# A change to a kernel

A Trainium2 kernel in Tile. Each change is traced through the code before it is run; then its result is given, and at the end why.

## The inputs

From the reference program:

~~~python
D_MODEL = 1024
BATCH = 1
SEQ = 512
DEPTH = 2
DEC_BATCH = 8
DEC_SEQ = 16
PAST_LEN = 256
CHUNK = 64
N_PREV_CHUNKS = 8
WINDOW = N_PREV_CHUNKS * CHUNK
BAND = (N_PREV_CHUNKS + 1) * CHUNK
N_HEADS = 8
HEAD_DIM = 64
ATTN_W = N_HEADS * HEAD_DIM
CONV_W = 512
CONV_K = 3
REL_CLIP = 128
N_REL = 2 * REL_CLIP + 1
D_FF = 2816
EPS = 1e-6
NEG_INF = -1e30
IN_COLS = 3 * CONV_W + 3 * ATTN_W + 2 * D_MODEL
kernel_name = "hybrid_shortconv_chunkband_macaron_step"
_drawn_inputs = setup_inputs
def setup_inputs(seed: int = 0) -> dict:
    key = jax.random.key(seed)
    ks = jax.random.split(key, 24)
    f32 = jnp.float32
    kv_rows = min(WINDOW, PAST_LEN)
    def nrm(k, shape, scale):
        return jax.random.normal(k, shape, f32) * scale
    def gain(k, shape):
        return 1.0 + 0.02 * jax.random.normal(k, shape, f32)
    return {
        "x_prompt": nrm(ks[0], (BATCH, SEQ, D_MODEL), 1.0),
        "x_sample": nrm(ks[1], (DEC_BATCH, DEC_SEQ, D_MODEL), 1.0),
        "cache_k": nrm(ks[2], (DEPTH, DEC_BATCH, kv_rows, N_HEADS, HEAD_DIM), 1.0),
        "cache_v": nrm(ks[3], (DEPTH, DEC_BATCH, kv_rows, N_HEADS, HEAD_DIM), 1.0),
        "state_conv": nrm(ks[4], (DEPTH, DEC_BATCH, CONV_K - 1, CONV_W), 1.0),
        "norm_ffn1": gain(ks[5], (DEPTH, D_MODEL)),
        "w_ffn1_gu": nrm(ks[6], (DEPTH, D_MODEL, 2 * D_FF), D_MODEL ** -0.5),
        "w_ffn1_down": nrm(ks[7], (DEPTH, D_FF, D_MODEL), D_FF ** -0.5),
        "norm_mix": gain(ks[8], (DEPTH, D_MODEL)),
        "w_in": nrm(ks[9], (DEPTH, D_MODEL, IN_COLS), D_MODEL ** -0.5),
        "b_gate": nrm(ks[10], (DEPTH, 2 * D_MODEL), 0.02),
        "w_conv": nrm(ks[11], (DEPTH, CONV_K, CONV_W), CONV_K ** -0.5),
        "rel_bias": nrm(ks[12], (DEPTH, N_HEADS, N_REL), 0.1),
        "w_conv_out": nrm(ks[13], (DEPTH, CONV_W, D_MODEL), CONV_W ** -0.5),
        "w_attn_out": nrm(ks[14], (DEPTH, ATTN_W, D_MODEL), ATTN_W ** -0.5),
        "w_o": nrm(ks[15], (DEPTH, D_MODEL, D_MODEL), D_MODEL ** -0.5),
        "norm_ffn2": gain(ks[16], (DEPTH, D_MODEL)),
        "w_ffn2_gu": nrm(ks[17], (DEPTH, D_MODEL, 2 * D_FF), D_MODEL ** -0.5),
        "w_ffn2_down": nrm(ks[18], (DEPTH, D_FF, D_MODEL), D_FF ** -0.5),
        "norm_final": gain(ks[19], (D_MODEL,)),
    }
def setup_inputs(seed=0):
    import zlib
    import numpy as np
    out = dict(_drawn_inputs(seed))
    spreads = {}
    factors = {'norm_ffn1': 3.304,
     'b_gate': 29.241,
     'rel_bias': 20.466,
     'norm_ffn2': 5.412,
     'norm_final': 8.049}
    for name, (base, spread) in spreads.items():
        noise = np.random.default_rng([zlib.crc32(name.encode()), seed]).standard_normal(out[name].shape)
        drawn = base * np.exp(spread * noise) if base else spread * noise
        out[name] = __import__('jax').numpy.asarray(drawn.astype(out[name].dtype))
    for name, factor in factors.items():
        out[name] = (out[name] * factor).astype(out[name].dtype)
    return out
~~~

## The kernel

This version passes the check below. Parts that the changes do not touch are left out, as marked.

~~~python
from contextlib import ExitStack
import numpy as np
import concourse.bass as bass
import concourse.tile as tile
from concourse import mybir
from concourse._compat import with_exitstack
from concourse.masks import make_identity
F32 = mybir.dt.float32
F32R = mybir.dt.float32r
AF = mybir.ActivationFunctionType
ALU = mybir.AluOpType
PSUM = bass.MemoryType.PSUM
P = 128
# ... lines 14 to 17 left out
NB = 8
TS = 16
T = SEQ + NB * TS
HT = T // 2
# ... lines 22 to 27 left out
KT = D // P
FT = FF // P
FH = FT // 2
CT = CW // P
# ... lines 32 to 37 left out
NP = KT // 2
# ... lines 39 to 42 left out
GROUPS = (T - FEAT) // P
# ... lines 44 to 51 left out
XT4, XN6, XT7, X21, X22, X11, XT5 = range(7)
# ... lines 53 to 59 left out
    at = 0
# ... lines 61 to 65 left out
    at, n = chunk_at(name, j)
    return n == 4 and at + n < FT
def ffn_order(name):
    chunks, plain = FFNS[name]
    out, held, j0 = [], [], 0
    for n in chunks:
        ms = list(range(KT)) if held else []
        step = max(2, -(-KT // n))
        for j in range(j0, j0 + n):
            out.append(("std" if j < plain else "gu", j))
            if ms and by_seven(name, held[0]):
                for _ in range((ROWS if n > 2 else (1, 1)).count(j - j0)):
                    out.append(("rows", (ms[:4], held)))
                    ms = ms[4:]
            elif ms:
                out.append(("down", [(m, held) for m in ms[:step]]))
                ms = ms[step:]
        held = list(range(j0, j0 + n))
# ... lines 84 to 87 left out
def mixer_order():
    mix = lambda *rows: ("mix", rows)
# ... lines 90 to 99 left out
def stages():
    out, done = [], []
    def end(kind):
# ... lines 103 to 107 left out
        held = 0
# ... lines 109 to 130 left out
        held = 0
        for what, _ in mixer_order():
# ... lines 133 to 143 left out
def two(ps):
    return ps[:, :, :HT]
def halves(t):
    return t.rearrange("p (a b) -> p a b", a=2)
@with_exitstack
def trunk(ctx: ExitStack, tc: tile.TileContext, xin, wst, small, pbias, samplebias, kcache, vcache, gfin,
          yout, yrows, ko, vo, co):
    nc = tc.nc
    PE, DVE, ACT, POOL, SP = nc.tensor, nc.vector, nc.scalar, nc.gpsimd, nc.sync
    cp = ctx.enter_context(tc.tile_pool(name="cp", bufs=1))
    xp = ctx.enter_context(tc.tile_pool(name="xp", bufs=1))
    hp = ctx.enter_context(tc.tile_pool(name="hp", bufs=KT))
    wp = ctx.enter_context(tc.tile_pool(name="wp", bufs=3))
    tp = ctx.enter_context(tc.tile_pool(name="tp", bufs=4))
    sp = ctx.enter_context(tc.tile_pool(name="sp", bufs=2))
    ps = ExitStack()
    banks = {}
    def layout(name, pairs):
        ps.close()
        banks.clear()
        for tag, n in (("acc", 2 * pairs), ("pr", 4 - 4 * pairs), ("att", 4)):
            if n:
                banks[tag] = ps.enter_context(
                    tc.tile_pool(name=f"{tag}{name}", bufs=n, space=PSUM, reuse_waits="tile"))
    ORDERED = {mybir.EngineType.PE, mybir.EngineType.DVE, mybir.EngineType.Activation}
    def acc(name):
        return banks["acc"].tile([P, 2, 512], F32, tag="acc", name=name)
# ... lines 171 to 175 left out
        return tp.tile([P, UW], F32, tag="t", name=name)[:, :T]
    def split(hi, lo, src):
        ACT.copy(hi, src)
        DVE.tensor_tensor(out=lo, in0=src, in1=hi.bitcast(F32), op=ALU.subtract)
# ... lines 180 to 188 left out
    inner, at = set(), 0
# ... lines 190 to 199 left out
    lent, lean, at = {}, set(), 0
    for name, (_, units) in zip([f"{k}{l}" for l in range(L) for k in "amb"], stages()):
# ... lines 202 to 220 left out
                raw = pool[0].tile([P, CH], F32, tag="raw", name=f"raw{n}", bufs=1)
            else:
                raw = wp.tile([P, CH], F32, tag="raw", name=f"raw{n}", bufs=3)
# ... lines 224 to 226 left out
    def add(out, a, b, op=ALU.add):
        DVE.tensor_tensor(out=out, in0=a, in1=b, op=op)
# ... lines 229 to 281 left out
        hi = wp.tile([P, CH], F32R, tag="whi", name=f"whi{i}", bufs=3)
        lo = wp.tile([P, CH], F32R, tag="wlo", name=f"wlo{i}", bufs=3)
# ... lines 284 to 290 left out
    def flush():
        for lo, src, hi in pending:
            DVE.tensor_tensor(out=lo, in0=src, in1=hi.bitcast(F32), op=ALU.subtract)
        pending.clear()
    used = [0]
    def slab(hold=False):
# ... lines 297 to 315 left out
    hold = [False]
    class Tiles:
# ... lines 318 to 320 left out
        def take(self):
            if self.at == self.n:
                self.cur, (kind, _, width) = slab(hold[0])
                assert kind == "plain"
                self.at, self.n = 0, width // P
            j = self.at
            self.at += 1
            return tuple(c[:, j * P : (j + 1) * P] for c in self.cur)
    tiles = Tiles()
# ... lines 330 to 332 left out
        ACT.activation(two(ps), halves(x[m]), AF.Copy, scale=scale)
    def multiply(ps, ws, xs, first, last, seeded=False):
        (wh, wl), (xh, xl) = ws, xs
        for j, (w, x) in enumerate(((wh, xh), (wh, xl), (wl, xh))):
            for a in range(2):
                PE.matmul(ps[:, a, :HT], w, x[a] if isinstance(x, tuple) else x[:, a * HT : (a + 1) * HT],
                          start=first and j == 0 and not seeded, stop=last and j == 2,
                          skip_group_check=seeded)
    def steps(ps, ops, at=(), seeded=False):
# ... lines 342 to 347 left out
    def product(ps, ops, at=(), seeded=False):
        for _ in steps(ps, ops, at, seeded):
            pass
# ... lines 351 to 376 left out
            raws.append(wp.tile([P, CH], F32, tag="raw", name="raw0", bufs=3))
# ... lines 378 to 406 left out
    class Stats:
# ... lines 408 to 432 left out
        def rows(ps, turned):
            for i in range(2):
                q = slice(i * HP, (i + 1) * HP)
                PE.matmul(ps[i], ones[q].to_broadcast([HP, P]), turned[q, : ps[i].shape[1]], start=True, stop=True)
# ... lines 437 to 443 left out
        DVE.tensor_tensor(out=halves(out), in0=two(ps), in1=halves(rr), op=ALU.mult)
    class Expand(Stats):
# ... lines 446 to 453 left out
        def final(self, m, square=True, late=False):
# ... lines 455 to 465 left out
            end = m == KT - 1
# ... lines 467 to 469 left out
            B = E[:, 0:3:2] if not odd else halves(tmp(f"xb{n}")) if late else O[:, 3:5]
# ... lines 471 to 483 left out
            else:
# ... lines 485 to 494 left out
                def rest():
                    ACT.copy(hi[:, 0:3], O[:, 0:3])
                    self.late.append((lo[:, 0:3], O[:, 0:3], hi[:, 0:3]))
                    if end:
                        self.flush()
# ... lines 500 to 506 left out
        def plain(self, m):
# ... lines 508 to 510 left out
            def low(lo, src, hi):
                DVE.scalar_tensor_tensor(out=lo, in0=src, scalar=g, in1=hi.bitcast(F32),
                                         op0=ALU.mult, op1=ALU.subtract)
# ... lines 514 to 518 left out
            hi, lo = (self.fp.tile([P, 7, HT], F32R, name=f"x{i}{n}", tag=f"x{i}{kp}") for i in ("hi", "lo"))
            self.ops.append((hi, lo))
            if kp % 2 == 0:
                self.side = [hp.tile([P, T], F32R, tag=f"h{i}", name=f"x2{i}{n}") for i in ("hi", "lo")]
# ... lines 523 to 552 left out
        def flush(self):
            for lo, src, hi in self.late:
                DVE.tensor_tensor(out=lo, in0=src, in1=hi.bitcast(F32), op=ALU.subtract)
            self.late.clear()
        def weights(self, m):
            if m == KT - 3:
                source(next(i for i in range(used[0], len(slabs)) if slabs[i][0] == "gu" and slabs[i][2] == 1))
            elif m == KT - 1:
                self.flush()
                ahead()
                flush()
                begin()
# ... lines 565 to 574 left out
        def total(self, ps):
            self.sums([self.ssum], ps)
# ... lines 577 to 585 left out
    def opening(fp, name, goff, n, pairs, tails):
        ACT.copy(early, epst)
        ex = Expand(fp, name, goff)
        h = []
        whi, wlo = (wp.tile([P, CH], F32R, tag=f"w{t}", name=f"w{t}0", bufs=3) for t in ("hi", "lo"))
# ... lines 591 to 619 left out
        def begun():
            ex.total(att(f"nps{name}"))
            ex.root()
            ex.diagonal()
        at = {2: {4: begun}, 3: {1: lambda: ex.spread([att(f"nbc{name}_{a}")[:, :HT] for a in range(2)])}}
# ... lines 625 to 661 left out
        ex.rest = None
        return ex
    def seven(n, bank, X, c1, u2, c5, first, second, third, last):
# ... lines 665 to 670 left out
        def weights():
            with tc.high_priority(offset=150):
                return chunk()
# ... lines 674 to 700 left out
    held = []
    def gate_up(fp, n, ex, first, tails, put, j, pair, later, at, halve):
# ... lines 703 to 709 left out
        every, most, end = range(NP), range(NP - 1), range(NP - 1, NP)
        g, u = tmp(f"g{n}"), tmp(f"u{n}")
        t1, t2 = slice(0, HT), slice(HT, T)
# ... lines 713 to 715 left out
        if first:
# ... lines 717 to 749 left out
            s2 = quiet()
# ... lines 751 to 776 left out
        else:
# ... lines 778 to 799 left out
            s2 = slab(True)[0]
# ... lines 801 to 811 left out
        DVE.tensor_tensor(out=g[:, t1], in0=pa, in1=rho[:, t1], op=ALU.mult)
# ... lines 813 to 815 left out
        def tail(weights=True):
# ... lines 817 to 831 left out
            if weights:
                ahead()
        tails.append(tail)
    class Pair:
# ... lines 836 to 838 left out
        def product(self, n, u, g, hi, lo, held=None):
            if self.E is None:
                z = self.E = self.fp.tile([P, 3, HT], F32, name=f"de{n}", tag="even", bufs=1)
                DVE.tensor_tensor(out=z[:, 0:3:2], in0=halves(u), in1=halves(g), op=ALU.mult)
                DVE.tensor_tensor(out=z[:, 1], in0=z[:, 0], in1=z[:, 2], op=ALU.subtract)
                at, kinds = slice(0, 2), (X11, XT5)
            else:
                z = self.O = self.fp.tile([P, 5, HT], F32, name=f"do{n}", tag="odd", bufs=1)
                DVE.tensor_tensor(out=z[:, 3:5], in0=halves(u), in1=halves(g), op=ALU.mult)
                at, kinds = slice(3, 5), (X21, X22)
                self.later.append(self)
                self.work = self.rest()
            flush()
            def parts():
                ACT.copy(halves(hi), z[:, at])
                self.low(halves(lo), halves(hi), z[:, at])
            self.keep(kinds, hi, lo)
            if held is None:
                parts()
            else:
                held.append(parts)
        def even(self, u):
# ... lines 861 to 863 left out
            hi, lo = (hp.tile([P, T], F32R, tag=f"h{i}", name=f"e{i}{n}") for i in ("hi", "lo"))
            add(self.A[:, 0], u[:, :HT], u[:, HT:], ALU.subtract)
            for a, z in enumerate((u[:, :HT], self.A[:, 0])):
                ACT.copy(halves(hi)[:, a], z)
                self.low(halves(lo)[:, a], halves(hi)[:, a], z)
            self.keep((X11, XT5), hi, lo)
        def odd(self, u):
            A, B = self.A, self.B
            hi, lo = (hp.tile([P, T], F32R, tag=f"h{i}", name=f"o{i}{self.name}") for i in ("hi", "lo"))
# ... lines 873 to 876 left out
            self.low(lo, hi, u)
            self.keep((X21, X22), hi, lo)
        def mixed(self):
            hi, lo = (hp.tile([P, T], F32R, tag=f"h{i}", name=f"t{i}{self.name}") for i in ("hi", "lo"))
            ACT.copy(halves(hi), self.B)
            self.low(halves(lo), halves(hi), self.B)
            self.keep((XN6, XT7), hi, lo)
# ... lines 884 to 886 left out
            self.low(lo, hi, self.A[:, 1])
            self.keep((XT4,), hi, lo)
        def low(self, lo, hi, z):
            DVE.tensor_tensor(out=lo, in0=z, in1=hi.bitcast(F32), op=ALU.subtract)
# ... lines 891 to 894 left out
        def rest(self):
            E, O = self.E, self.O
            for o, a, b in ((XN6, E[:, 1], O[:, 4]), (XT4, O[:, XN6], O[:, 3])):
                DVE.scalar_tensor_tensor(out=O[:, o], in0=a, scalar=-1.0, in1=b,
                                         op0=ALU.mult, op1=ALU.subtract)
            DVE.tensor_tensor(out=O[:, XT7], in0=O[:, 4], in1=E[:, 2], op=ALU.subtract)
            yield
            hi, lo = (hp.tile([P, T], F32R, tag=f"h{i}", name=f"t{i}{self.name}") for i in ("hi", "lo"))
            ACT.copy(halves(hi), O[:, 1:3])
            yield
            self.low(halves(lo), halves(hi), O[:, 1:3])
            self.keep((XN6, XT7), hi, lo)
            yield
            hi, lo = (self.fp.tile([P, HT], F32R, tag=f"t4{i}{self.i}", name=f"t4{i}{self.name}", bufs=1)
                      for i in ("hi", "lo"))
            ACT.copy(hi, O[:, 0])
            yield
            self.low(lo, hi, O[:, 0])
            self.keep((XT4,), hi, lo)
            yield
# ... lines 915 to 919 left out
    def down_rows(fp, n, ms, pairs, tails, later):
        A, B = (acc(f"d{i}{n}") for i in "ab")
        a, b = ([z[:, u, :HT] for u in range(2)] for z in (A, B))
        c = [att(f"dc{n}_{u}")[:, :HT] for u in range(2)]
        t1, t2 = slice(0, HT), slice(HT, T)
        second = ms[0] > 0
# ... lines 926 to 940 left out
        def stage(name, ps, scale=0.5):
            z = fp.tile([P, 2, HT], F32, tag="cap", name=f"{name}{n}", bufs=6)
            if ps is A:
                ACT.activation(z, two(A), AF.Copy, scale=scale)
# ... lines 945 to 948 left out
        def send(z, r, cols):
            for u in range(2):
                POOL.dma_start(x[ms[2 * u + r]][:, cols], z[:, u], accum_op=ALU.add)
        def take(ps, r, cols, scale=0.5):
            for u in range(2):
                xs = x[ms[2 * u + r]][:, cols]
                DVE.scalar_tensor_tensor(out=xs, in0=ps[u], scalar=scale, in1=xs, op0=ALU.mult, op1=ALU.add)
# ... lines 956 to 965 left out
        with soon():
            take(b, 0, t1)
# ... lines 968 to 970 left out
        mul(a, s1, 0, XN6, False)
        u2 = stage("u2_", A)
        mul(c, s1, 1, XT5, True)
        c5 = stage("c5_", c, -0.5)
        s2 = slab(True)[0]
        if second:
            tail()
        mul(a, s2, 0, XT7, False)
        with soon():
            take(a, 1, t2, -0.5)
        send(c5, 1, t2)
        flush()
        ahead()
        mul(c, s2, 1, X22, False)
        with soon():
            take(c, 0, t2)
        send(u2, 0, t2)
        s3 = slab(True)[0]
        ahead()
        mul(a, s3, 0, XT4, False)
        take(a, 1, t1, -0.5)
        flush()
    def ffn(name, fp, ex, goff, after, end=False):
# ... lines 994 to 998 left out
        hold[0] = True
        pds = {}
        def begun(name, j, m):
            pds[m] = acc(f"pd{name}_{j}_{m}")
            seed(pds[m], m, 2.0)
        def seeded_down(name, a, js, nxt):
            for m, _ in a:
                end = m == KT - 1
                pd = acc(f"pd{name}_{js[0]}_{m}") if end else pds.pop(m)
                if m == 0:
                    ws = [[tiles.take() for _ in js] for i in range(2)]
                    for p, w, ks in ((pd, ws[0], js[:-1]), (pds[1], ws[1], js[:2]),
                                     (pd, ws[0], js[-1:]), (pds[1], ws[1], js[2:])):
                        for j in ks:
                            multiply(p, w[j - js[0]], act[j], False, j == js[-1], True)
                elif m > 1:
                    product(pd, [act[j] for j in js], seeded=not end)
                if end:
                    DVE.scalar_tensor_tensor(out=halves(x[m]), in0=two(pd), scalar=0.5,
                                             in1=halves(x[m]), op0=ALU.mult, op1=ALU.add)
                    flush()
                    begin()
                else:
                    if m == KT - 3:
                        nxt.weights(m)
                    ACT.activation(halves(x[m]), two(pd), AF.Copy, scale=0.5)
                    if m + 2 < KT - 1:
                        begun(name, js[0], m + 2)
                    flush()
                nxt.final(m, late=m >= KT - 2)
        mode = ExitStack()
        free = max(plain, min(j for j in range(FT) if by_seven(name, j))) + 2
        def order(engines):
            mode.close()
            mode.enter_context(tc.manual_schedule(engines=engines))
        order(ORDERED)
        if plain:
            for i, j in enumerate(range(0, plain, 2)):
                pairs[j] = Pair(fp, f"{name}_{j}", i, later, None)
            ex = opening(fp, name, goff, plain, [pairs[j] for j in range(0, plain, 2)], tails)
        for what, a in ffn_order(name):
            if what == "gu" and a == free:
                order({mybir.EngineType.PE})
            if what == "cut":
                order(ORDERED)
            if what in ("std", "cut"):
                continue
            if what == "gu":
                pair = None
                if by_seven(name, a):
                    i, odd = divmod(a - chunk_at(name, a)[0], 2)
                    if not odd:
                        at = chunk_at(name, a)[0]
                        rows = at and by_seven(name, at - 1)
                        pairs[a] = Pair(fp, f"{name}_{a}", i, later, TURNS[i if rows else i + 2])
                    pair = pairs[a - odd]
                if after is not None and a == FT - 1 and chunks[-1] > 4:
                    for m in range(2):
                        begun(name, last, m)
                gate_up(fp, f"{name}_{a}", ex, a == plain, tails, act.__setitem__, a, pair, later,
                        a - chunk_at(name, a)[0], end and a >= last)
                continue
            if what == "rows":
                ms, js = a
                down_rows(fp, f"{name}_{js[0]}_{ms[0]}", ms, [pairs[j] for j in js[::2]], tails, later)
# ... lines 1064 to 1071 left out
            if end and js[0] == last:
# ... lines 1073 to 1077 left out
            for m, js in a:
                if js[0] == last and m < 2 and first_two:
                    if m == 0:
                        two_pd = [acc(f"pd{name}_{js[0]}_{i}") for i in range(2)]
                        ws = [[tiles.take() for _ in js] for i in range(2)]
                        for ks in (js[:-1], js[-1:]):
                            for p, w in zip(two_pd, ws):
                                for j in ks:
                                    multiply(p, w[j - js[0]], act[j], j == js[0], j == js[-1])
                    pd = two_pd[m]
                else:
                    pd = acc(f"pd{name}_{js[0]}_{m}")
                    product(pd, [act[j] for j in js])
                done = nxt and m == KT - 1
                if nxt:
                    nxt.weights(m)
                DVE.scalar_tensor_tensor(out=halves(x[m]), in0=two(pd), scalar=0.5,
                                         in1=halves(x[m]), op0=ALU.mult, op1=ALU.add)
                if not done:
                    flush()
                if nxt:
                    nxt.final(m)
        hold[0] = False
        if not nxt:
            flush()
        mode.close()
        return nxt
    def mixer(l, after):
        with tc.tile_pool(name=f"yp{l}", bufs=1, reuse_waits="tile") as yp, \
             tc.tile_pool(name=f"op{l}", bufs=1, reuse_waits="tile") as op:
            yas = yp.tile([P, CT, T], F32, name=f"ya{l}")
# ... lines 1109 to 1114 left out
            t1, t2 = slice(0, HT), slice(HT, T)
            cs = st.caps[:, t1], st.caps[:, t2], op.tile([P, HT], F32, name=f"c5{l}")
# ... lines 1117 to 1121 left out
            with tc.tile_pool(name=f"mp{l}", bufs=2, reuse_waits="tile") as mp:
                cn = mp.tile([P, CT, 2 * (1 + NB)], F32, name=f"cn{l}", bufs=1)
                rr2 = mp.tile([P, T], F32, name=f"rr2{l}", bufs=1)
                def pair(n, *given):
                    return seven(f"{l}_{n}", pr, ops.X, *cs, *given)
                def upper(u):
                    return lambda pb: add(u[:, t1], pb, cs[0]), lambda pc: add(u[:, t2], pc, cs[1])
                def lower(g, scale=-1.0):
# ... lines 1130 to 1132 left out
                    def second(pa):
                        add(g[:, t2], pa, cs[2])
                        by(t2, g[:, t2])
# ... lines 1136 to 1145 left out
                def gate_pair(m):
                    u, g = gates[m], gates[m + 1] = tmp(f"g{l}_{m}"), tmp(f"g{l}_{m + 1}")
                    def third():
                        DVE.tensor_tensor(out=u, in0=u, in1=rr, op=ALU.mult)
                    return both(f"g{m}", u, g, third, lambda: None)
                def others():
# ... lines 1152 to 1154 left out
                            yield from conv(l, i, pair, upper, cs[2], rr2, cn, ycs[i])
                        u, g = tmp(f"b{l}_{c}"), tmp(f"b{l}_{c + 1}")
                        def third():
                            DVE.tensor_tensor(out=u, in0=u, in1=rr, op=ALU.mult)
                            DVE.tensor_tensor(out=ycs[c], in0=ycs[c], in1=u, op=ALU.mult)
                        def last():
                            DVE.tensor_tensor(out=ycs[c + 1], in0=ycs[c + 1], in1=g, op=ALU.mult)
                        yield from both(f"b{c}", u, g, third, last)
                    POOL.dma_start(co[l], cn)
                    yield from gate_pair(0)
# ... lines 1165 to 1192 stand in the diff
            self.l, self.h = l, h
            self.ts = [tuple(pool.tile([P, 3, HT], F32R, name=f"t{i}{l}_{kp}") for i in ("hi", "lo"))
                       for kp in range(NP)]
            self.a = [halves(z) for z in first]
            self.b = [halves(second[kp % len(second)]) for kp in range(NP)]
            t1, t2 = slice(0, HT), slice(HT, T)
            of_h = lambda odd, c: lambda kp: tuple(z[:, c] for z in h[2 * kp + odd])
            made = lambda i: lambda kp: tuple(z[:, i] for z in self.ts[kp])
            self.X = {"11": of_h(0, t1), "T5": of_h(0, t2), "21": of_h(1, t1), "22": of_h(1, t2),
                      "N6": made(0), "T7": made(1), "T4": made(2)}
# ... lines 1203 to 1217 left out
        def late(self, kp):
# ... lines 1219 to 1225 left out
    def outputs(l, gp, X, st, cs, ycp, yas, sigmoid, gates):
        rr, t1, t2 = st.rr, slice(0, HT), slice(HT, T)
        spare = [gp.tile([P, 2, T], F32, name=f"mm{l}_{i}") for i in range(2)]
        ycs = [z[:, i] for z in ycp for i in range(2)]
        mm = [spare[i // 2][:, i % 2] for i in range(CT)] + ycs
        stage = [halves(st.caps)] + [gp.tile([P, 2, HT], F32, name=f"rs{l}_{i}") for i in range(2)]
        apart[0] = gp
        lend_one(after_mix[slabs[used[0]][1]])
        X11, X21, X22, XN6, XT5, XT7, XT4 = (X[i] for i in ("11", "21", "22", "N6", "T5", "T7", "T4"))
# ... lines 1235 to 1241 left out
        def gate_pair(m, at):
            n = f"{l}_{m}"
            pa, pb, pc = (att(f"q{i}{n}")[:, :HT] for i in "abc")
            s0 = quiet()
            block(pa, s0, 0, X11, every, True, True)
            ACT.copy(c1, pa)
            due()
            u, g = gates[m], gates[m + 1] = tmp(f"g{n}"), tmp(f"g{n}_1")
            prep(used[0] + 1)
            flush()
            at[0]()
            block(pb, s0, 1, X21, every, True, True)
            add(u[:, t1], pb, c1)
            s1 = slab(True)[0]
            flush()
            block(pa, s1, 0, XN6, every, False, True)
            ACT.copy(u2, pa)
            block(pc, s1, 1, XT5, every, True, True)
            ACT.copy(c5, pc)
            at[1]()
            s2 = slab(True)[0]
            block(pa, s2, 0, XT7, every, False, True)
            add(g[:, t2], pa, c5)
            DVE.tensor_tensor(out=g[:, t2], in0=g[:, t2], in1=rr[:, t2], op=ALU.mult)
            flush()
            ahead()
            at[2]()
            block(pc, s2, 1, X22, every, False, True)
            add(u[:, t2], pc, u2)
            s3 = slab(True)[0]
            DVE.tensor_tensor(out=u, in0=u, in1=rr, op=ALU.mult)
            lates.append(lambda: sigmoid(u, m))
            if m == 2:
                for i in range(2):
                    sigmoid(gates[i], i)
            block(pa, s3, 0, XT4, every, False, True)
            DVE.tensor_tensor(out=g[:, t1], in0=pa, in1=rr[:, t1], op=ALU.mult)
            lates.append(lambda: sigmoid(g, m + 1, -1.0))
            flush()
        def parts(pool, tag, name, src):
            hi, lo = (pool.tile([P, T], F32R, tag=f"{tag}{i}", name=f"{name}{i}") for i in ("hi", "lo"))
            split(hi, lo, src)
            return hi, lo
        def out(m, y, then=None, post=None):
            due()
            py = acc(f"py{l}_{m}")
            product(py, y)
# ... lines 1289 to 1291 left out
            if m < KT:
                DVE.tensor_tensor(out=halves(mm[m]), in0=two(py), in1=halves(g), op=ALU.mult)
            else:
                DVE.tensor_tensor(out=halves(g), in0=two(py), in1=halves(g), op=ALU.mult)
# ... lines 1296 to 1299 left out
        yc, ya = [], []
        mo = [None] * KT
        srcs = [yas[:, c, :] for c in range(CT)]
        x, moves = {}, []
        def take(y, name, cs, srcs):
            for c in cs:
                y.append(parts(gp, f"y{c}", f"{name}{l}_{c}", srcs[c]))
        def take_even(c):
            y = tuple(gp.tile([P, T], F32R, tag=f"y{c}{i}", name=f"ya{l}_{c}{i}") for i in ("hi", "lo"))
            split(*(z[:, t1] for z in y), srcs[c][:, t1])
            ya.append(y)
# ... lines 1311 to 1317 stand in the diff
            z = ycp[i].rearrange("p c (a b) -> p (c a) b", a=2)
            e1, e2, o1, o2 = (z[:, k] for k in range(4))
            add(e1, e1, e2, ALU.subtract)
            add(e2, o2, e2, ALU.subtract)
# ... lines 1322 to 1331 stand in the diff
            yield
            low(lo, e1, hi)
            yield
        za = yas.rearrange("p (i c) (a b) -> p i (c a) b", i=2, a=2)
        def mix(n):
            e1, e2, o1, o2 = (za[:, :, k] for k in range(4))
            if n == 0:
                add(e1, e1, e2, ALU.subtract)
            elif n == 1:
                add(e2, o2, e2, ALU.subtract)
            else:
                minus(*((o2, e1) if n == 2 else (o1, o2)))
# ... lines 1344 to 1351 stand in the diff
                    ACT.copy(hi, z)
        def rest(*ks):
            for k in ks:
                for hi, lo, z in place(k):
                    low(lo, z, hi)
# ... lines 1357 to 1366 stand in the diff
            a, b = ([z[:, u, :HT] for u in range(2)] for z in (A, B))
            c = [att(f"rc{n}_{u}")[:, :HT] for u in range(2)]
            s1, s2, s5 = stage
            def mul(ps, s, half, k, start):
                for u in range(2):
                    for i in range(2):
                        kp = half * NP + 2 * u + i
                        wh, wl = (z[:, kp * P : (kp + 1) * P] for z in s)
                        xh, xl = kind(name, i, k)
                        for j, (w, x_) in enumerate(((wh, xh), (wh, xl), (wl, xh))):
                            PE.matmul(ps[u], w, x_, start=start and i == 0 and j == 0,
                                      stop=i == 1 and j == 2, skip_group_check=True)
            def gated(r, src, t, scale=None):
                for u in range(2):
                    g = gs[2 * r + u][:, t]
                    if scale is None:
                        DVE.tensor_tensor(out=g, in0=src[u], in1=g, op=ALU.mult)
                    else:
                        DVE.scalar_tensor_tensor(out=g, in0=src[u], scalar=scale, in1=g,
                                                 op0=ALU.mult, op1=ALU.mult)
            def moved(r):
                for u in range(2):
                    ACT.copy(mm[ms[2 * r + u]], gs[2 * r + u])
            w = quiet()
            mul(a, w, 0, X11, True)
            ACT.copy(s1, two(A))
# ... lines 1393 to 1395 left out
            if first:
                first()
            mul(b, w, 1, X21, True)
            add(s1, two(B), s1)
            w = slab(True)[0]
            flush()
            mul(a, w, 0, XN6, False)
            ACT.copy(s2, two(A))
            gated(0, [s1[:, u] for u in range(2)], t1)
            if mid:
                mid()
            mul(c, w, 1, XT5, True)
            for u in range(2):
                ACT.copy(s5[:, u], c[u])
            w = slab(True)[0]
            mul(a, w, 0, XT7, False)
# ... lines 1412 to 1425 stand in the diff
            gated(1, a, t1, -1.0)
            if name == "co":
                lates.append(lambda: moved(0))
                moves.append(lambda: moved(1))
            if end:
                flush()
        def total(*ms):
            for m in ms:
                add(mm[m], mm[m], gates[KT + m])
        def begun(*ms):
            for m in ms:
                mo[m] = tuple(hp.tile([P, T], F32R, tag=f"h{i}", name=f"m{l}_{m}{i}") for i in ("hi", "lo"))
        def given(*ms):
            for m in ms:
                split(*mo[m], mm[m])
        none = lambda: None
        def going(*zs):
            return lambda: [next(z) for z in zs]
        gate_pair(2, [none, none, lambda: take(yc, "yc", range(CT), ycs)])
        z = [mixed(i) for i in range(2)]
        room("co")
        out(0, yc, None, going(z[0]))
        out(1, yc, None, going(*z))
        out(2, yc, None, going(*z))
        out(3, yc, None, going(z[1]))
# ... lines 1451 to 1464 stand in the diff
        given(4)
        total(6, 7)
        given(5, 6, 7)
        return mo
    def attention(l, h, norms, stats, ops, mp, yas, ycp, both, others):
        rr = norms.rr
        npair = H // 2
        nt = T // P
        NQ = SEQ // P
        KS = PAST + TS
        bd = mp.tile([P, NB, npair, 2 * TS], F32, name=f"bd{l}", bufs=1)
        POOL.memset(bd, 0.0)
        ks = mp.tile([P, npair, NB * TS], F32, name=f"ks{l}", bufs=1)
        qa, ka = {}, {}
        def qk(p):
# ... lines 1480 to 1487 left out
            def keys():
                POOL.dma_start(ko[l, :, p, :], k)
                POOL.tensor_copy(ks[:, p, :], k[:, SEQ:])
# ... lines 1491 to 1518 left out
        for make, kp in ((ops.early, 0), (ops.early, 1), (ops.early, 2), (ops.late, 0), (ops.early, 3),
                         (ops.late, 1), (ops.late, 2), (ops.late, 3)):
            make(kp)
        for i, _ in enumerate(qk(0)):
# ... lines 1523 to 1527 left out
        weights = {}
        def scores(p):
# ... lines 1530 to 1539 left out
            for rows in ((3,), (1,), (0, 2)):
                pss = [(pr if rows == (1,) else att)(f"pss{l}_{hh}_{rows[0]}") for hh in heads]
                spans, o = [], 0
                for i in rows:
# ... lines 1544 to 1560 left out
        def weigh(hh, s, st):
# ... lines 1562 to 1565 left out
            weights[hh] = s
        order = 0, 1, 3, 2
        width = [P * (NQ - j) for j in range(NQ)]
        at = {j: sum(width[i] for i in order[:n]) for n, j in enumerate(order)}
        turned = {}
        def turn(p, first=None):
# ... lines 1572 to 1575 left out
            def blocks(ps, e, js):
                s = weights[2 * p + e]
# ... lines 1578 to 1582 left out
            def take(copy, e, js, ps):
                n = sum(width[j] for j in js)
                with soon():
                    copy(pt[e][:, at[js[0]] : at[js[0]] + n], ps[:, :n])
            parts = ((0,), (DVE.tensor_copy,) * 2), ((1, 3), (DVE.tensor_copy, ACT.copy))
            if first is not None:
                parts = (((3, 2), (DVE.tensor_copy, ACT.copy)),) if first else (
                    parts[0], ((1,), (ACT.copy, DVE.tensor_copy)))
            for js, copies in parts:
                for e in range(2):
                    ps = (pr if first and not e else att)(f"ptp{l}_{2 * p + e}_{js[0]}")
                    blocks(ps, e, js)
                    take(copies[e], e, js, ps)
            if first is not None:
# ... lines 1597 to 1600 left out
            for e in range(2):
                take(DVE.tensor_copy, e, (2,), ps[:, e * width[2] :])
# ... lines 1603 to 1639 left out
        held = {}
        def sscores(b):
# ... lines 1642 to 1650 left out
            rows = slice(b * TS, (b + 1) * TS)
            vn = mp.tile([P, SEQ], F32, name=f"vn{n}", tag="bias")[:, :AW]
            POOL.memset(vn, 0.0)
            SP.dma_start(vn[:TS], vnew[rows])
            for e, kc in enumerate(kcs):
                POOL.tensor_copy(kc[:, :, PAST:], ks[:, e * npair // 2 : (e + 1) * npair // 2, rows])
# ... lines 1657 to 1729 left out
    def conv(l, c, pair, upper, c5, rr2, cn, y):
        n = f"{l}_{c}"
        t1, t2 = slice(0, HT), slice(HT, T)
# ... lines 1733 to 1736 left out
        first, half = upper(ct)
# ... lines 1738 to 1747 left out
        yield from pair(f"cv{c}", first, lambda pa: add(y[:, t2], pa, c5), third,
# ... lines 1749 to 1759 left out
    class Final:
        def __init__(self):
            self.st = Stats("f")
            self.ssum = pool[0].tile([P, FEAT], F32, tag="ssum", name="fsum", bufs=1)
            self.acc = sp.tile([P, 2 * GROUPS], F32, tag="facc", name="facc", bufs=1)
            self.root = sp.tile([P, 3 * GROUPS], F32, tag="froot", name="froot", bufs=1)
        def all(self, ops):
            ws = [slab(hold[0])[0] for _ in ops]
            flush()
            layout("e", 0)
            self.g = wp.tile([P, D], F32, tag="raw", name="gfin", bufs=3)
# ... lines 1771 to 1773 left out
            self.rows = [[pr(f"prow{i}{h}") for h in range(2)] for i in range(2)]
            self.y = [pool[0].tile([P, D], F32, tag="raw", name="yrow0", bufs=1)]
            self.y += [wp.tile([P, D], F32, tag="raw", name=f"yrow{i}", bufs=3) for i in range(1, GROUPS)]
            for m in range(KT):
                self.product(m, ops, ws)
                self.take(m)
# ... lines 1780 to 1789 left out
            self.half(0, 0, ops, ws)
# ... lines 1791 to 1793 left out
            self.half(0, 1, ops, ws)
            self.square(0, 1)
            st.spread([att(f"nbcf{i}")[:, : FEAT // 2] for i in range(2)], self.ssum, rr)
            self.rows.append([att(f"prow2{h}") for h in range(2)])
# ... lines 1798 to 1801 left out
            self.rest(0)
            for k in range(1, 4):
                self.out(k, rr)
            self.half(1, 0, ops, ws)
# ... lines 1806 to 1825 left out
        def product(self, m, ops, ws):
            self.pd = att(f"pdf{m}")[:, :FEAT]
            for k, ((xh, xl), (wh, wl)) in enumerate(zip(ops, ws)):
                for j, (w, z) in enumerate(((wh, xh), (wh, xl), (wl, xh))):
                    PE.matmul(self.pd, w[:, m * P : (m + 1) * P], z[:, :FEAT], start=k == 0 and j == 0,
                              stop=k == len(ops) - 1 and j == 2)
        def take(self, m):
            xm = x[m][:, :FEAT]
            add(xm, self.pd, xm)
            if m > 1:
                add(self.ssum, self.ssum, self.sq)
            self.sq = self.ssum if m == 0 else tmp(f"sqf{m}")[:, :FEAT]
            ACT.activation(self.sq, xm, AF.Square)
# ... lines 1839 to 1874 left out
        def rest(self, i, n=1):
            w = D // 2 // n
            for o in range(n):
                c = slice(o * w, (o + 1) * w)
                ACT.activation(self.y[i][:, c], self.y[i][:, c], AF.Copy, scale=self.column(i, 2))
                (ACT if o == n - 1 and i else SP).dma_start(yrows[i][:, c], self.y[i][:, c])
# ... lines 1881 to 1886 left out
    def open_pool(name):
        pool[0] = fp.enter_context(tc.tile_pool(name=name, bufs=1, reuse_waits="tile"))
    layout("f", 1)
    for l in range(L):
        if l == 0:
            open_pool("fp")
            ex = None
# ... lines 1894 to 1898 left out
        ex = mixer(l, after)
        if l < L - 1:
            ex = ffn(f"b{l}", pool[0], ex, 0,
# ... lines 1902 to 1909 left out
def _stream(i):
# ... lines 1911 to 1917 left out
    for l in range(L):
        def ffn(name, gu, down):
# ... lines 1920 to 1922 left out
            for what, a in ffn_order(name):
# ... lines 1924 to 1933 left out
                elif what == "rows":
                    parts.append(chunks(held))
                    held = []
                    ms, js = a
# ... lines 1938 to 1948 left out
        rows = {"q": q, "k": k, "B": _cols(B), "C": _cols(C), "V": _cols(V), "g": _cols(g),
                "co": _cols(i["w_conv_out"][l]), "ao": _cols(i["w_attn_out"][l]), "o": _cols(i["w_o"][l])}
        held = []
        for what, m in mixer_order():
# ... lines 1953 to 1958 left out
            elif what == "rows":
                out.append(chunks(held))
                held = []
                name, ms = m
# ... lines 1963 to 1988 left out
_OUTS = {
# ... lines 1990 to 1995 left out
def kernel(**inputs):
# ... lines 1997 to 2009 left out
    y, yr, ko, vo, co = (np.asarray(r[f"out_{n}"]) for n in _OUTS)
# ... lines 2011 to 2025 left out
~~~

## The check

Each version is built for the chip and then run in the instruction-level simulator with its race detector on. The run must end, and the outputs must be finite and agree with the reference within bounds. A version can fail by a data race, a semaphore race, a deadlock, NaN or inf, wrong values, a read of memory that it has not written, or a refusal by the build. The simulator fills memory that was never written with NaN and refuses most reads of bytes that still belong to an earlier tile. Tile gives a tile its slot at its first write; tiles of one tag take their slots in the order in which the code first writes them, while other ready work may be reordered; a deadlock over slots is found when the kernel is built.

## Change 1, to the kernel above

~~~diff
--- before.py
+++ after.py
@@ -1165,28 +1165,29 @@
                 with tc.manual_schedule(engines={mybir.EngineType.PE}):
                     attention(l, h, st, stats, ops, mp, yas, ycp, both, others())
             layout(f"g{l}", 1)
-            with tc.tile_pool(name=f"gp{l}", bufs=1, reuse_waits="tile") as gp, \
-                 tc.manual_schedule(engines=ORDERED):
+            order = ExitStack()
+            order.enter_context(tc.manual_schedule(engines=ORDERED))
+            with tc.tile_pool(name=f"gp{l}", bufs=1, reuse_waits="tile") as gp:
                 hold[0] = True
                 mo = outputs(l, gp, ops.X, st, cs, ycp, yas, sigmoid, gates)
         ex = after()
-        with tc.manual_schedule(engines=ORDERED):
-            hold[0] = True
-            first = [acc(f"po{l}_{m}") for m in range(2)]
-            ws = [[tiles.take() for _ in mo] for _ in first]
-            for ks in ((0, 2, 1, 3), range(KT // 2, KT)):
-                for p, w in zip(first, ws):
-                    for k in ks:
-                        multiply(p, w[k], mo[k], k == 0, k == KT - 1)
-            for m in range(KT):
-                po = first[m] if m < 2 else acc(f"po{l}_{m}")
-                if m > 1:
-                    product(po, mo)
-                ex.weights(m)
-                DVE.tensor_tensor(out=halves(x[m]), in0=two(po), in1=halves(x[m]), op=ALU.add)
-                if m < KT - 1:
-                    flush()
-                ex.final(m)
+        hold[0] = True
+        first = [acc(f"po{l}_{m}") for m in range(2)]
+        ws = [[tiles.take() for _ in mo] for _ in first]
+        for ks in ((0, 2, 1, 3), range(KT // 2, KT)):
+            for p, w in zip(first, ws):
+                for k in ks:
+                    multiply(p, w[k], mo[k], k == 0, k == KT - 1)
+        for m in range(KT):
+            po = first[m] if m < 2 else acc(f"po{l}_{m}")
+            if m > 1:
+                product(po, mo)
+            ex.weights(m)
+            DVE.tensor_tensor(out=halves(x[m]), in0=two(po), in1=halves(x[m]), op=ALU.add)
+            if m < KT - 1:
+                flush()
+            ex.final(m)
+        order.close()
         return ex
     class Operands:
         def __init__(self, l, pool, h, first, second):
@@ -1311,7 +1312,9 @@
         def low(lo, z, hi):
             DVE.tensor_tensor(out=lo, in0=z, in1=hi.bitcast(F32), op=ALU.subtract)
         def room(name):
-            x[name] = tuple(gp.tile([P, 2, 3, HT], F32R, tag=f"x{i}", name=f"x{i}{name}{l}") for i in ("hi", "lo"))
+            for k in EXTRA:
+                x[name, k] = tuple(gp.tile([P, 2, HT], F32R, tag=f"x{EXTRA.index(k)}{i}",
+                                           name=f"x{i}{name}{l}_{EXTRA.index(k)}") for i in ("hi", "lo"))
         def minus(out, a):
             DVE.scalar_tensor_tensor(out=out, in0=a, scalar=-1.0, in1=out, op0=ALU.mult, op1=ALU.subtract)
         def mixed(i):
@@ -1322,10 +1325,12 @@
             minus(o2, e1)
             minus(o1, o2)
             yield
-            hi, lo = (u[:, i] for u in x["co"])
-            ACT.copy(hi, z[:, 1:])
+            for k in EXTRA:
+                ACT.copy(x["co", k][0][:, i], z[:, 1 + EXTRA.index(k)])
             yield
-            low(lo, z[:, 1:], hi)
+            for k in EXTRA:
+                hi, lo = (u[:, i] for u in x["co", k])
+                low(lo, z[:, 1 + EXTRA.index(k)], hi)
             yield
             hi, lo = (u[:, t2] for u in yc[2 * i])
             ACT.copy(hi, e1)
@@ -1344,8 +1349,7 @@
         def place(k):
             if k == XT5:
                 return [(*(u[:, t2] for u in ya[2 * i]), za[:, i, 0]) for i in range(2)]
-            c = EXTRA.index(k)
-            return [(*(u[:, :, c] for u in x["ao"]), za[:, :, 1 + c])]
+            return [(*x["ao", k], za[:, :, 1 + EXTRA.index(k)])]
         def high(*ks):
             for k in ks:
                 for hi, _, z in place(k):
@@ -1357,10 +1361,10 @@
         EXTRA = XT7, XT4, XN6
         def kind(name, i, k):
             if k in EXTRA:
-                return tuple(z[:, i, EXTRA.index(k)] for z in x[name])
+                return tuple(z[:, i] for z in x[name, k])
             hi, lo = (yc if name == "co" else ya)[2 * i + (k in (X21, X22))]
             return tuple(z[:, t2 if k in (X22, XT5) else t1] for z in (hi, lo))
-        def rows(name, ms, first, mid=None, late=None, end=False):
+        def rows(name, ms, first, mid=None, late=None, end=False, defer=False):
             n = f"{name}{l}_{ms[0]}"
             gs = [gates[m + (KT if name == "ao" else 0)] for m in ms]
             B, A = (acc(f"r{i}{n}") for i in "ba")
@@ -1412,14 +1416,20 @@
             add(s5, two(A), s5)
             flush()
             ahead()
-            gated(1, [s5[:, u] for u in range(2)], t2, -1.0)
+            if defer:
+                moves.append(lambda: gated(1, [s5[:, u] for u in range(2)], t2, -1.0))
+            else:
+                gated(1, [s5[:, u] for u in range(2)], t2, -1.0)
             if late:
                 late()
             mul(c, w, 1, X22, False)
             for u in range(2):
                 add(s2[:, u], c[u], s2[:, u])
             w = slab(True)[0]
-            gated(0, [s2[:, u] for u in range(2)], t2)
+            if defer:
+                moves.append(lambda: gated(0, [s2[:, u] for u in range(2)], t2))
+            else:
+                gated(0, [s2[:, u] for u in range(2)], t2)
             mul(a, w, 0, XT4, False)
             if not end:
                 flush()
@@ -1451,14 +1461,15 @@
         gate_pair(4, [going(*z), going(*z), none])
         gate_pair(6, [none] * 3)
         rows("co", (4, 5, 6, 7), None)
-        gate_pair(8, [lambda: moves[0](), lambda: (take_even(0), take(ya, "ya", [1], srcs)),
+        gate_pair(8, [none, lambda: (moves[0](), take_even(0), take(ya, "ya", [1], srcs)),
                       lambda: (take_even(2), take(ya, "ya", [3], srcs))])
         room("ao")
-        gate_pair(10, [lambda: (mix(0), mix(1)), lambda: (mix(2), high(XT5)),
-                       lambda: (mix(3), rest(XT5), high(XN6))])
-        rows("ao", (0, 1, 2, 3), lambda: rest(XN6), lambda: (high(XT7), rest(XT7)), lambda: (high(XT4), rest(XT4)))
-        gate_pair(12, [lambda: total(0, 1), none, lambda: total(2, 3)])
-        gate_pair(14, [none, lambda: (begun(*range(4)), given(0, 2)), none])
+        gate_pair(10, [lambda: (mix(0), mix(1)), lambda: (mix(2), high(XT5), high(XN6)),
+                       lambda: (mix(3), rest(XN6), high(XT7))])
+        rows("ao", (0, 1, 2, 3), lambda: (rest(XT5), high(XT4)), lambda: rest(XT7), lambda: rest(XT4), False, True)
+        gate_pair(12, [moves[1], moves[2], lambda: total(0, 1)])
+        pre = lambda: total(2)
+        gate_pair(14, [pre, lambda: (begun(*range(4)), given(0, 2)), lambda: total(3)])
         rows("ao", (4, 5, 6, 7), None, lambda: given(1, 3), None, True)
         begun(*range(4, KT))
         total(4, 5)
~~~

### Trace

1. The diff, hunk by hunk.
- `mixer`: one `manual_schedule(engines=ORDERED)`, held by an ExitStack `order`, now spans `outputs`, `after()` and the `po` loop. The accumulators `po` are unchanged.
- `room`: one pair of `[P, 2, 3, HT]` tiles becomes six tiles `[P, 2, HT]`, keyed `x[name, k]`.
- `mixed`: the single copy and single `low` become three each.
- `place`, `kind`: index the new tiles.
- `rows`: a `defer` flag pushes two `gated(..., t2)` calls into `moves`.
- Call list: `moves[0]` goes one slot later in `gate_pair(8)`; `high`/`rest` are redistributed; `gate_pair(12)` gets `[moves[1], moves[2], total(0, 1)]`; `gate_pair(14)` gets `total(2)`, `given(0, 2)`, `total(3)`.

2. Space and shapes of `room`. T = 512 + 8·16 = 640, so HT = 320. Old: 2·3·320·4 = 7680 bytes per tile, two tiles, 15360. New: 2·320·4 = 2560 bytes, six tiles, 15360. The total is unchanged.
`z[:, 1 + EXTRA.index(k)]` is `[P, 320]`, and so is `x["co", k][0][:, i]`. In `place`, `za[:, :, 1 + c]` is `[P, 2, 320]` and matches `x["ao", k]`. `EXTRA` is assigned in `outputs` before any of these closures is called.

3. Are the ao operands written before they are read? By `1 + EXTRA.index`, XT7 is index 1 (e2), XT4 index 2 (o1), XN6 index 3 (o2).
- `gate_pair(10)` at[0]: mix(0) and mix(1) make e1 and e2. at[1]: mix(2) makes o2, then high(XT5), high(XN6). at[2]: mix(3) makes o1, then rest(XN6), high(XT7).
- `rows("ao", (0..3))`: `first` does rest(XT5) and high(XT4), `mid` does rest(XT7), `late` does rest(XT4).
- The multiplies run X11, X21, XN6, then `mid`, XT5, XT7, `late`, X22, XT4. XN6's low part exists since `gate_pair(10)`; XT5's was made in `first`; XT7's in `mid`; XT4's in `late`. mix(3) writes only o1, so e1 still holds its value for rest(XT5).
Every read follows its write.

4. The index of `moves`. `out` handles co rows 0 to 3, and `rows("co", (4, 5, 6, 7), None)` is the only co call printed, so moves[0] is `moved(1)`. `rows("ao", (0, 1, 2, 3), ..., False, True)` then appends moves[1] = gated(1, s5, t2, -1.0) and moves[2] = gated(0, s2, t2). The list for `gate_pair(12)` is evaluated after that. Each closure keeps its own `gs`, `s2`, `s5`. The names resolve.

5. Are s2 and s5 overwritten before the deferred reads? They are `stage[1]` and `stage[2]`, the `rs` tiles. `gate_pair(12)` writes c1 before at[0], and u2 and c5 before at[1]. Where c1, u2, c5 come from in `outputs` is left out (1235 to 1241); `cs` is passed in and consists of caps halves and the `c5` tile, which would not overlap the `rs` tiles. This cannot be closed on the printed lines.

6. Who holds the `tmp` slots? `tmp` returns `tp.tile([P, UW], F32, tag="t", ...)`, from `tp` with `bufs=4`. Each `gate_pair(m)` makes two, gates[m] and gates[m + 1].
The slot of u is taken at its first write, `add(u[:, t1], pb, c1)`, which is after at[0] and before at[1]. The slot of g is taken at `add(g[:, t2], pa, c5)`, after at[1] and before at[2].

7. `gate_pair(8)`. Gates 4 to 7 fill the four slots after `rows("co")`. moved(0) sits in `lates` and is run by `due()` after `ACT.copy(c1, pa)`, so it frees gates 4 and 5. gates[8] takes one of those at `add(u[:, t1])`. At at[1] moves[0] copies 6 and 7 out. gates[9] then takes 5's slot. Shifting moves[0] by one position is therefore harmless. `gate_pair(10)` takes the two slots of 6 and 7.

8. `gate_pair(12)` before the change. The slots hold gates 8, 9, 10, 11. at[0] was `total(0, 1)`, that is `add(mm[m], mm[m], gates[KT + m])` with KT = 1024/128 = 8, the last read of gates[8] and gates[9]. It preceded `add(u[:, t1], ...)`, so gates[12] found a slot.

9. `gate_pair(12)` after the change. at[0] is moves[1]: `gs[2 * r + u]` with r = 1 gives gates 10 and 11, which `total(2)` and `total(3)` still read in `gate_pair(14)`. Nothing is freed. Next comes the first write of gates[12]. Its four possible slots:
- gates[8]: read by moves[2] at at[1] and by total(0, 1) at at[2].
- gates[9]: the same.
- gates[10]: total(2), `gate_pair(14)` at[0].
- gates[11]: total(3), `gate_pair(14)` at[2].
All four are live, and every remaining reader stands after this write in the code.

10. Can another order rescue it? `add`, `gated` and `total` are all `DVE.tensor_tensor` or `DVE.scalar_tensor_tensor`, and `ORDERED` contains DVE. The diff enters `manual_schedule(engines=ORDERED)` before `outputs`, so DVE keeps the code's order. The add waits for a slot release, and the releases wait behind the add on DVE. A single extra free slot would break the cycle, but `bufs=4` leaves none. The printed `tmp` return has no other pool.

11. `gate_pair(14)` repeats it: gates[14] is written after total(2), but gates[15] is written before total(3). By then 8, 9 and 10 would be free for 12, 13 and 14, and 11 still held for 15. This is a second cycle, met only after the first.

12. The remaining place. The schedule region now also covers `after()`, whose content is left out; the `po` loop itself is only re-indented, and `order.close()` follows it. Values through `given` are in order: total(0) and total(2) precede given(0, 2), and total(1) and total(3) precede given(1, 3).

13. Weighing. The operand split, indices and data order hold. The unclosed question of step 5 could give wrong data only if the build succeeded. The slot cycle of step 9 is certain under the fixed DVE order and is found while the kernel is built. The forecast is a deadlock over the `t` slots at the first write of gates[12].

Verdict before the run: it deadlocks (chance of passing: 4 in 100).

### Result

The version deadlocked.

~~~text
DeadlockException: Deadlock detected!
Tile g0_12_8445 (needed by I-8468, InstTensorTensor from kernel.py::228) is waiting for a slot of tag 't' of pool 'tp' (bufs=4); all of that tag's slots are held by g0_10_1_8170, g0_10_8169, g0_8_1_8015, g0_8_8014.
Tile raw112_8647 (needed by I-8648, InstDMACopy from kernel.py::225) is waiting for a slot of tag 'raw' of pool 'wp' (bufs=3); all of that tag's slots are held by raw109_8386, raw110_8501, raw111_8521.
If the tiles on a line above must be live at the same time, raise bufs= for their tag or give some of them another tag.
  line 2018, in kernel: with tile.TileContext(nc) as tc:
~~~

## Trying a fix

Step 9 found it: g0_12_8445, first written by add at line 228, needs one of the four t slots held by g0_8_8014, g0_8_1_8015, g0_10_8169 and g0_10_1_8170, gates 8 to 11. Step 11's second cycle, gates[15] before total(3), needs mending too; raw112_8647 likely only waits behind the first.

~~~diff
--- before.py
+++ after.py
@@ -1468,7 +1468,7 @@
                        lambda: (mix(3), rest(XN6), high(XT7))])
         rows("ao", (0, 1, 2, 3), lambda: (rest(XT5), high(XT4)), lambda: rest(XT7), lambda: rest(XT4), False, True)
-        gate_pair(12, [moves[1], moves[2], lambda: total(0, 1)])
+        gate_pair(12, [lambda: (moves[2](), total(0, 1)), moves[1], none])
         pre = lambda: total(2)
-        gate_pair(14, [pre, lambda: (begun(*range(4)), given(0, 2)), lambda: total(3)])
+        gate_pair(14, [pre, lambda: (begun(*range(4)), given(0, 2), total(3)), none])
         rows("ao", (4, 5, 6, 7), None, lambda: given(1, 3), None, True)
         begun(*range(4, KT))
~~~

The last reads of gates 8 and 9 now precede the first writes of gates 12 and 13; total(2) and total(3) likewise free 10 and 11 before 14 and 15. Each gated call still precedes its total, and both stay deferred. No tile is added. Left open: the left-out c1, u2 and c5 must not share s5, and the widened schedule over after() was never reached by the build. Passing is more likely than not. Chance of passing: 77 in 100.

The patched version passed the check.

The pass confirms that the two patched lists cure the `t` slot cycle for the check; the patched version was not run on a chip. Both deferrals stay, but `moves[2]` and `total(0, 1)` now share `at[0]`, so that spacing is given up. "Step 11's second cycle" is miscounted: gates[13], written before `at[2]`, was the second, and is mended too. The gates[15] change was not tested alone. That `raw112` only waits behind the first was a guess.

## Why change 1 failed

The deciding rule is that a tile takes its slot at its first write and frees it only after its last access. It comes from the stated Tile behaviour and the message. Before the change `at[0]` of `gate_pair(12)` was `total(0, 1)`, the last read of gates 8 and 9, so gates 12 and 13 both found a slot. `total(2, 3)` at `at[2]` did the same for 14 and 15.

On a chip. The build stops while the instructions are being ordered, so no program exists and nothing reaches a chip.

The trace in hindsight. Steps 6, 8, 9 and 10 decided it.

Step 11 is false in "This is a second cycle". Gates[13] is first written by `add(g[:, t2], pa, c5)`, before `at[2]` runs `total(0, 1)`, so gates 8 to 11 are all still held there as well. The gates[15] cycle is the third (not run). For the same reason step 10's "A single extra free slot would break the cycle" holds for gates[12] alone: with one more slot the deadlock would move to gates[13] (not run).

Step 5 rested on left-out lines. The patched version reads `s2` at `at[0]`, after the copy into `c1`, and `s5` at `at[1]`, after the copies into `u2` and `c5`, and it passes, which settles those reads in the simulator. A read of `s2` as late as `at[1]` was not tested. The patched version keeps the split operand tiles and the longer ordered region, so steps 2, 3 and 12 are supported.

To carry over. When last reads of tiles sharing a tag are postponed in a stream kept in code order, list the live tiles at each later first write of that tag and check that at least one of the `bufs` slots is free there, or can be freed by accesses that do not wait for that write. A deferred call that touches a tile without being its last access frees nothing.
